# A change to a kernel

A Trainium2 kernel in raw Bass. Each change is traced through the code before it is run; then its result is given, and at the end why.

## The inputs

From the reference program:

~~~python
D_MODEL = 1024
BATCH = 1
SEQ = 512
DEPTH = 1
GDN_HEADS = 8
GDN_HEAD_DIM = 128
GDN_WIDTH = GDN_HEADS * GDN_HEAD_DIM
GDN_CHUNK = 64
CONV_K = 5
DIL_GROUPS = ((128, 1), (512, 4), (2048, 16))
DIL_N_GROUPS = 3
DIL_HEADS_PER_GROUP = 4
DIL_HEADS = DIL_N_GROUPS * DIL_HEADS_PER_GROUP
DIL_HEAD_DIM = 128
DIL_WIDTH = DIL_HEADS * DIL_HEAD_DIM
DIL_OUT_WIDTH = DIL_HEADS_PER_GROUP * DIL_HEAD_DIM
DIL_BLOCK = 64
REL_BUCKETS = 32
REL_MAX_DIST = 1024
D_FF = 4 * D_MODEL
EPS = 1e-6
NEG = -1e30
C_QA = 0
C_KA = C_QA + GDN_WIDTH
C_VA = C_KA + GDN_WIDTH
C_ZA = C_VA + GDN_WIDTH
C_AF = C_ZA + GDN_WIDTH
C_AB = C_AF + GDN_HEADS
C_BF = C_AB + GDN_HEADS
C_BB = C_BF + GDN_HEADS
C_QB = C_BB + GDN_HEADS
C_KB = C_QB + DIL_WIDTH
C_VB = C_KB + DIL_WIDTH
C_GA = C_VB + DIL_WIDTH
C_GB = C_GA + D_MODEL
IN_COLS = C_GB + D_MODEL
DEPTH_2 = 2
GRID_W = 64
ROPE_THETA = 10000.0
HEAD_DIM = 64
BLOCK = 128
WINDOW = 128
A_HEADS = 6
A_KV_HEADS = 2
B_HEADS = 6
B_KV_HEADS = 2
C_HEADS = 4
def setup_inputs(seed=0):
    out = dict(first_inputs(seed))
    for name, value in second_inputs(seed + 1).items():
        if name != "x":
            out[name + "_2"] = value
    return out
def setup_inputs(seed=0):
    import zlib
    import numpy as np
    out = dict(_drawn_inputs(seed))
    spreads = {}
    factors = {'norm_g_2': 8.0,
     'a_q_norm_2': 8.0,
     'a_k_norm_2': 8.0,
     'b_sink_2': 8.0,
     'c_q_norm_2': 8.0,
     'c_kv_norm_2': 8.0,
     'final_g_2': 2.668}
    for name, (base, spread) in spreads.items():
        noise = np.random.default_rng([zlib.crc32(name.encode()), seed]).standard_normal(out[name].shape)
        drawn = base * np.exp(spread * noise) if base else spread * noise
        out[name] = __import__('jax').numpy.asarray(drawn.astype(out[name].dtype))
    for name, factor in factors.items():
        out[name] = (out[name] * factor).astype(out[name].dtype)
    return out
~~~

## The kernel

This version passes the check below. Parts that the changes do not touch are left out, as marked.

~~~python
from contextlib import ExitStack
import math
import numpy as np
import concourse.bass as bass
from concourse import mybir
F32 = mybir.dt.float32
F32R = mybir.dt.float32r
ALU = mybir.AluOpType
ACT = mybir.ActivationFunctionType
AX = mybir.AxisListType.X
P = 128
S = 512
TT = S // P
D = 1024
KO = D // P
# ... lines 16 to 22 left out
LAYERS = 2
RAW_SLOTS = 3
SPLIT_SLOTS = 2
SLOT = KO * 256
BANKS = 8
# ... lines 28 to 44 left out
    for hf in range(2):
# ... lines 46 to 77 left out
    for at, rel, ok in ((0, o1, np.abs(o1) <= 64), (1024, o2 * 4, np.abs(o2) <= 64),
                        (1280, o2 * 4, (o2 % 4 == 0) & (np.abs(o2) <= 4 * 64))):
# ... lines 80 to 96 left out
def shape_constants():
    i = np.arange(P)
    row, col = i[:, None], i[None, :]
# ... lines 100 to 110 left out
    tabs = []
# ... lines 112 to 131 left out
def build(nc, xT, cols, base, gdnc, tabs, wgate, relb, sel, small, wts, out, scratch, old):
    subs = sub_list()
    offs = np.concatenate([[0], np.cumsum([P * k * n for _, _, k, n in subs])])
# ... lines 135 to 137 left out
    with ctx:
        def sb(name, shape):
            return ctx.enter_context(nc.sbuf_tensor(name, shape, F32))
        def sem(name):
            return ctx.enter_context(nc.semaphore(name))
        psum = [ctx.enter_context(nc.psum_tensor(f"bank{i}", [P, 512], F32)) for i in range(BANKS)]
# ... lines 144 to 149 stand in the diff
            def stage(self, s, barrier=True):
                i = STAGES.index(s)
                if i and self.who != "pool":
                    table[("end", STAGES[i - 1], self.who)] = (sems[STAGES[i - 1], self.who], self.n)
                self.sem, self.n = sems[s, self.who], 0
                for w in ("pe", "act", "dve"):
                    if i and barrier:
                        self.wait_ge(*at(("end", STAGES[i - 1], w)))
                if s == "zgate" and barrier:
                    self.wait_ge(*at(("end", "gdn", "pool")))
            def last(self):
                return self.sem, self.n
            def wait_ge(self, s, v):
                if v > self.seen.get(s.name, 0):
                    self.seen[s.name] = v
                    self.eng.wait_ge(s, v)
            def did(self, *labels, free=None):
                self.n += 1
                for l in labels:
                    assert l not in table, l
                    table[l] = (self.sem, self.n)
                if free:
                    frees.setdefault(free, []).append((self.sem, self.n))
                return self.sem, 1
        def at(label):
            if not known:
                return psum_sem, 0
            s, v = known[label]
            return byname[s], v
        byname = {s.name: s for s in sems.values()}
        psum_sem = sems["load", "pe"]
        XH = [ctx.enter_context(nc.sbuf_tensor(f"x_part{i}", [P, KO, S], F32R)) for i in range(2)]
# ... lines 182 to 184 left out
        BASE = sb("BASE", [P, 3 * P])
        COL = sb("COL", [P, NCOL])
        ident, ones, bones = (BASE[:, i * P:(i + 1) * P] for i in range(3))
        STAT = sb("STAT", [P, 8 * 64 + 1])
        def wk(at, *shape):
            n = int(np.prod(shape))
            v = WK[:, at:at + n]
            if len(shape) == 2:
                return v.rearrange("p (a b) -> p a b", b=shape[1])
            if len(shape) == 3:
                return v.rearrange("p (a b c) -> p a b c", b=shape[1], c=shape[2])
            return v
        def col(name, i=0, n=1):
            a = COLS[name][0] + i
            return COL[:, a:a + n]
        def parts(name, at, *shape):
            n = int(np.prod(shape))
            out = []
            for i in range(2):
                t = nc.alloc_sbuf_tensor_at(name=f"{name}{i}", shape=[P, *shape], dtype=F32R, offset=wk_base + 4 * (at + i * n))
                out.append(t)
            return out
        XT = wk(8192, KO, S)
        WS = parts("w_part", 0, SPLIT_SLOTS * SLOT)
# ... lines 209 to 220 left out
        out_done = sem("out_done")
# ... lines 222 to 234 left out
        def weights(chunk, c):
            i = next(i for i, (n, c0, k, m) in enumerate(subs) if n == chunk and c0 <= c < c0 + m)
            _, c0, k, n = subs[i]
            a = i % SPLIT_SLOTS * SLOT
            q["pe"].wait_ge(*at(("split", i)))
            return [w[:, a:a + k * n].rearrange("p (k n) -> p k n", n=n) for w in WS], c - c0, i
        first_after_gdn = next(i for i, x in enumerate(subs) if x[0] == "Z0")
        rounded = [0]
        def ahead(chunk=None, c=0, upto=None):
            act = q["act"]
            if upto is None:
                upto = next(i for i, (n, c0, k, m) in enumerate(subs) if n == chunk and c0 <= c < c0 + m) + SPLIT_SLOTS
                if upto < first_after_gdn + SPLIT_SLOTS:
                    upto = min(upto, first_after_gdn - 1)
            while rounded[0] <= min(upto, len(subs) - 1):
                i = rounded[0]
                _, _, k, n = subs[i]
                if i >= SPLIT_SLOTS:
                    act.wait_ge(*at(("subfree", i - SPLIT_SLOTS)))
                act.wait_ge(*at(("w", i)))
                act.eng.activation(WS[0][:, i % SPLIT_SLOTS * SLOT:i % SPLIT_SLOTS * SLOT + k * n],
                                   RAW[:, i % RAW_SLOTS * SLOT:i % RAW_SLOTS * SLOT + k * n], ACT.Copy).then_inc(*act.did(("hi", i)))
                rounded[0] += 1
        def used(i):
            table[("subfree", i)] = q["pe"].last()
        block = ctx.enter_context(nc.Block())
        q = {}
        def job(name, pool=range(BANKS)):
            pe = q["pe"]
            turn = turns.get(tuple(pool), 0)
            turns[tuple(pool)] = turn + 1
            bank = pool[turn % len(pool)]
            for s, v in old_frees.get(tenant.get(bank), []):
                pe.wait_ge(byname[s], v)
            if known and bank in tenant:
                assert tenant[bank] in old_frees, ("never freed", tenant[bank])
            tenant[bank] = name
            banks[name] = bank
            return psum[bank]
        turns, tenant = {}, {}
        def ps(name):
            return psum[old_banks.get(name, 0)]
        def fm(name, chunk, c0, src, bank=None, start=True, stop=True, need=None):
            pe = q["pe"]
            W, c, i = weights(chunk, c0)
            b = bank if bank is not None else job(name)
            kn = len(src[0])
            for k in range(kn):
                if need:
                    pe.wait_ge(*at(need(k)))
                for n, (w, x) in enumerate(((0, 0), (0, 1), (1, 0))):
                    mm = pe.eng.matmul(b[:, :], W[w][:, k, c:c + P], src[x][k], start=start and k == 0 and n == 0,
                                       stop=stop and k == kn - 1 and n == 2)
            mm.then_inc(*pe.did(*([("pe", name)] if stop else [])))
            used(i)
        def tm(bank, lo, chunk, c0, n, src, labels=()):
            pe = q["pe"]
            W, c, i = weights(chunk, c0)
            for k in range(KO):
                for j, (w, x) in enumerate(((0, 0), (1, 0), (0, 1))):
                    mm = pe.eng.matmul(bank[:, lo:lo + n], src[x](k), W[w][:, k, c:c + n], start=k == 0 and j == 0,
                                       stop=k == KO - 1 and j == 2)
            mm.then_inc(*pe.did(*labels))
            used(i)
# ... lines 299 to 308 stand in the diff
            b = job(nm)
            SQ = norm_mem(nm)[0]
            for k in range(n):
# ... lines 312 to 320 stand in the diff
                if k >= 4:
# ... lines 322 to 328 stand in the diff
            act.wait_ge(*act.last())
            act.eng.activation(RSB, RSB, ACT.Exp, scale=-0.5).then_inc(*act.did((nm, "rs")))
            if split:
                for k in range(KO):
                    act.wait_ge(*at((nm, "tmp", k)))
                    act.eng.activation(XH[0][:, k, :], norm_mem(nm)[2][:, k % 2, :], ACT.Copy).then_inc(*act.did((nm, "hi", k)))
        def dve_norm(nm, src, wcol, dst=None):
            dve = q["dve"]
            _, RSB, TMP = norm_mem(nm)
            dve.wait_ge(*at((nm, "rs")))
            def low(k):
                dve.wait_ge(*at((nm, "hi", k)))
                dve.eng.tensor_tensor(XH[1][:, k, :], TMP[:, k % 2, :], XH[0][:, k, :].bitcast(F32), ALU.subtract).then_inc(*dve.did((nm, "h", k)))
            for k in range(KO):
                if dst is None and k >= 2:
                    low(k - 2)
                    dve.wait_ge(*dve.last())
                o = dst[:, k, :] if dst is not None else TMP[:, k % 2, :]
                dve.eng.scalar_tensor_tensor(out=o, in0=src[:, k, :], scalar=col(wcol, k), in1=RSB,
                                             op0=ALU.mult, op1=ALU.mult).then_inc(*dve.did((nm, "tmp", k)))
            if dst is None:
                low(KO - 2)
                low(KO - 1)
# ... lines 352 to 357 left out
        VTOK = wk(22784, TT, HEADS, P)
        KTOK = wk(26880, TT, HEADS, P)
        OTOK = wk(30976, TT, HEADS, P)
# ... lines 361 to 368 left out
        WGS = parts("w_gate_part", 19200, KO, 32)
        GF = wk(19712, S)
        def load_pe():
# ... lines 372 to 377 left out
            for k in range(KO):
                pe.wait_ge(*at(("n1", "h", k)))
                for j, (w, x) in enumerate(((0, 0), (1, 0), (0, 1))):
                    mm = pe.eng.matmul(b[0:32, :], WGS[w][:, k, :], HTS[x][k], start=k == 0 and j == 0, stop=k == KO - 1 and j == 2)
            mm.then_inc(*pe.did(("pe", "gatesT")))
        def gates_turn_pe():
# ... lines 384 to 386 left out
            for t in range(TT):
                mm = pe.eng.transpose(b[:, t * 32:(t + 1) * 32], GF[0:32, t * P:(t + 1) * P], ident[0:32, 0:32])
            mm.then_inc(*pe.did(("pe", "gates")))
        def gates_sum_pe():
# ... lines 391 to 394 left out
            for t in range(TT):
# ... lines 396 to 398 left out
                mm = pe.eng.matmul(b[:, 64 + t * 16:64 + t * 16 + 16], ones, Gg[:, t, :], start=True, stop=True)
# ... lines 400 to 476 left out
        def qkv_pe():
# ... lines 478 to 485 left out
            def turn(c):
                for i in range(4):
# ... lines 488 to 490 left out
                    for t in range(TT):
                        mm = pe.eng.transpose(b[:, t * P:(t + 1) * P], dst_tile(c, i)[:, t * P:(t + 1) * P], ident)
# ... lines 493 to 538 left out
                    act.eng.activation(SQ2[:, i, :], dst_tile(c, i), ACT.Square).then_inc(*act.did(("sq", c, i)))
# ... lines 540 to 597 left out
                    .then_inc(*dve.did(("scaled", c, i), *([("ktile", c, i)] if c >= 2 else [])))
        T_, U_, P_, A_, QM_ = range(5)
# ... lines 600 to 881 left out
        OBT = parts("ob_part", 22784, 4, S)
        QB = wk(26880, 3, S)
        KB = wk(28416, 3, S)
        VB = wk(29952, TT, 3 * P)
        LG = wk(31488, 2, 768)
        PT = wk(33024, 2, 768)
# ... lines 888 to 894 left out
        def dil_pe():
# ... lines 896 to 934 left out
            for hh in range(4):
# ... lines 936 to 958 left out
                bs = [job(("bv", hh, t)) for t in range(TT)]
# ... lines 960 to 997 left out
                    A.activation(BR[:, lo:lo + n], ps(("bias", hh, j))[:, 0:n], ACT.Copy).then_inc(*act.did(free=("bias", hh, j)))
# ... lines 999 to 1046 left out
        def dil_dve():
# ... lines 1048 to 1063 left out
                V.tensor_scalar(DST[:, n, 1:2], DST[:, n, 0:1], -1.0, None, ALU.mult).then_inc(*dve.did(("nm", n)))
            def scaled(n):
                dve.wait_ge(*at(("pr", n)))
                V.reciprocal(DRI[:, n:n + 1], DST[:, n, 2:3]).then_inc(*dve.did())
                dve.wait_ge(*dve.last())
                V.tensor_scalar(LG[:, n % 2, :], LG[:, n % 2, :], DRI[:, n:n + 1], None, ALU.mult).then_inc(*dve.did(("pn", n)))
            def out(n):
                hh, r = divmod(n, 4)
                dve.wait_ge(*at(("pe", ("ob", n))))
                hi, lo = (strided(x[:, hh, :])[:, r, :] for x in OBT)
# ... lines 1074 to 1122 left out
        def merge_dve():
# ... lines 1124 to 1126 left out
            for half in range(2):
# ... lines 1128 to 1132 left out
                for i in range(4):
                    dve.wait_ge(*at(("pe", ("WB", half, i))))
                    dve.wait_ge(*at(("sg", half, 1, i)))
                    V.tensor_tensor(SG[:, i, :], ps(("WB", half, i))[:, :], SG[:, i, :], ALU.mult).then_inc(*dve.did(free=("WB", half, i)))
                    dve.wait_ge(*dve.last())
                    V.tensor_tensor(TM[:, i, :], TM[:, i, :], SG[:, i, :], ALU.add).then_inc(*dve.did(("mg", half, 1, i)))
                for i in range(4):
                    dve.wait_ge(*at(("mgh", half, i)))
                    V.tensor_tensor(MG[1][:, 4 * half + i, :], TM[:, i, :], MG[0][:, 4 * half + i, :].bitcast(F32), ALU.subtract)\
                        .then_inc(*dve.did(("mgl", 4 * half + i)))
        Y = wk(14592, KO, S)
        def res_act(nm, jobs):
            act = q["act"]
# ... lines 1146 to 1164 stand in the diff
            for i in range(KO):
# ... lines 1166 to 1181 stand in the diff
        Y2 = wk(30976, KO, S)
        def ff_pe(hf):
# ... lines 1184 to 1190 stand in the diff
                    for i in range(4):
                        fm(("f2", hf, 4 * half + i), f"F2{hf}{half}{kb}", i * P, [[x[:, kb * KO + k, :] for k in range(KO)] for x in FT],
                           bank=bs[i], start=kb == 0, stop=kb == 1, need=lambda k: ("fl", hf, kb * KO + k))
        def ff_act(hf):
            act = q["act"]
            act.stage(f"ff{hf + 1}")
            for j in range(HF):
                act.wait_ge(*at(("relu", hf, j)))
                act.eng.activation(FT[0][:, j, :], RL[:, j % 4, :], ACT.Square).then_inc(*act.did(("fh", hf, j)))
# ... lines 1200 to 1205 left out
        def ff_dve(hf):
            dve = q["dve"]
            V = dve.eng
            dve.stage(f"ff{hf + 1}")
            def low(j):
                r = RL[:, j % 4, :]
                dve.wait_ge(*at(("fh", hf, j)))
                V.tensor_tensor(r, r, r, ALU.mult).then_inc(*dve.did())
                dve.wait_ge(*dve.last())
# ... lines 1215 to 1221 stand in the diff
            for k in range(KO):
                dve.wait_ge(*at(("pe", ("f2", hf, k))))
                if hf:
                    V.tensor_tensor(Y2[:, k, :], ps(("f2", hf, k))[:, :], Y2[:, k, :], ALU.add).then_inc(*dve.did(("y2", k), free=("f2", hf, k)))
                else:
                    V.tensor_copy(Y2[:, k, :], ps(("f2", hf, k))[:, :]).then_inc(*dve.did(free=("f2", hf, k)))
        def ffn_pe():
# ... lines 1229 to 1243 stand in the diff
        UQ = SMALL[:, 0:768].rearrange("p (k n) -> p k n", k=2)
        UKV = SMALL[:, 768:1280]
        LST = wk(36864, 256)
        QKF = wk(15360, 8, S)
        CQ = wk(19456, 4, S)
        CK = wk(21504, 4, S)
# ... lines 1250 to 1255 stand in the diff
        LGP = SQL
        SC_A, SC_C = 64 ** -0.5, 96 ** -0.5
        def attention_heads():
            out = []
            for kind in range(2):
                for t in range(3):
                    for o in range(2):
                        h = t + 3 * o
                        out.append((QKF[64 * o:64 * o + 64, 4 * kind + t, :], QKF[64 * o:64 * o + 64, 4 * kind + 3, :],
                                    (2 * kind + o) * 64, kind * 384 + h * 64, SC_A, "AB"[kind], h))
            for h in range(4):
                out.append((CQ[0:96, h, :], CK[0:96, h, :], 256 + 64 * h, 768 + 64 * h, SC_C, "C", h))
# ... lines 1268 to 1270 left out
        PTB = wk(14336, 2, S)
        def residual(l):
            return lambda k: [at(("residual", l, k))]
        def lay_pe(l):
# ... lines 1275 to 1290 stand in the diff
                pe.wait_ge(*at((L, "qn", i)))
                b = job((L, "rot", i))
                E.matmul(b[:, :], tab("ra") if i < 4 else tab("rb"), QKF[:, i, :], start=True, stop=True).then_inc(*pe.did(("pe", (L, "rot", i))))
            for i in range(4):
                fm((L, "C", i), f"L{l}C", i * P, HTS)
            for label in [(L, "csq", i) for i in range(3)]:
                pe.wait_ge(*at(label))
            b = job((L, "css", 0))
            E.matmul(b[:, :], ones, SQL[:, 0, :], start=True, stop=False)
            E.matmul(b[:, :], ones[0:64, :], SQL[0:64, 1, :], start=False, stop=True).then_inc(*pe.did(("pe", (L, "css", 0))))
# ... lines 1301 to 1308 left out
            def gates(g):
                bs = [job((L, "G", g, t)) for t in range(TT)]
# ... lines 1311 to 1341 left out
            def turn(n, t):
                tb = job((L, "pt", n, t), TURN_BANKS)
                pe.wait_ge(*at((L, "p", n, t)))
                for j in range(len(kts(heads[n][5], t))):
                    mm = E.transpose(tb[:, j * P:(j + 1) * P], LGP[:, t, j * P:(j + 1) * P], ident)
                mm.then_inc(*pe.did(("pe", (L, "pt", n, t))))
            def av(n, t):
# ... lines 1349 to 1354 left out
                for j, k in enumerate(ks):
                    mm = E.matmul(ob[:, t * 64:(t + 1) * 64], PTB[:, t % 2, j * P:(j + 1) * P], VT2[:, k, vc:vc + 64], start=j == 0, stop=j == len(ks) - 1)
# ... lines 1357 to 1366 left out
            for j in range(KO):
                b = job((L, "mt", j))
                pe.wait_ge(*at((L, "otm")))
                for t in range(TT):
# ... lines 1371 to 1392 stand in the diff
                act.wait_ge(*at(("pe", (L, "ass", i))))
                A.activation(RSL[:, i, :], ps((L, "ass", i))[:, :], ACT.Ln, bias=col("eps"), scale=1.0 / 64).then_inc(*act.did(free=(L, "ass", i)))
# ... lines 1395 to 1415 stand in the diff
                act.wait_ge(*at((L, "anorm")))
                A.activation(RSL[:, i, :], ps((L, "css", i))[:, :], ACT.Ln, bias=col("eps"), scale=1.0 / m).then_inc(*act.did(free=(L, "css", i)))
            act.wait_ge(*act.last())
            for i in range(2):
# ... lines 1420 to 1426 stand in the diff
                A.activation(CQ[0:96, h, :], ps((L, "uq", h))[0:96, :], ACT.Copy).then_inc(*act.did((L, "cqc", h), free=(L, "uq", h)))
            for h in range(4):
                act.wait_ge(*at(("pe", (L, "uk", h))))
                A.activation(CK[0:64, h, :], ps((L, "uk", h))[0:64, :], ACT.Copy).then_inc(*act.did(free=(L, "uk", h)))
            for t in range(TT):
                act.wait_ge(*at(("pe", (L, "uv", t))))
                A.activation(VT2[:, t, 256:512], ps((L, "uv", t))[:, 0:256], ACT.Copy).then_inc(*act.did(free=(L, "uv", t)))
            for g in range(2):
# ... lines 1435 to 1441 stand in the diff
            steps = len(heads) * TT
            for i in range(steps + 2):
                if i < steps:
# ... lines 1445 to 1451 left out
                    w = P * (4 if kind != "B" else 2 if t in (0, 3) else 3)
                    src = LGB[:, t, 0:w] if kind == "B" else ps((L, "l", n, t))[:, 0:w]
                    A.activation(LGP[:, t, 0:w], src, ACT.Exp, bias=LST[:, 8 * (n % 2) + 4 + t:8 * (n % 2) + 5 + t], scale=sc,
                                 accum_out=LST[:, 16 + 4 * (n % 2) + t:17 + 4 * (n % 2) + t])\
                        .then_inc(*act.did((L, "p", n, t), **(dict(free=(L, "l", n, t)) if kind != "B" else {})))
                    if t == TT - 1 and kind == "B":
                        A.activation(LST[:, 32 + 4 * (n % 2):36 + 4 * (n % 2)], LST[:, 8 * (n % 2) + 4:8 * (n % 2) + 8], ACT.Exp,
                                     bias=col("sink", 6 * l + h)).then_inc(*act.did((L, "esink", n)))
                if i >= 2 and i % 2 == 0:
# ... lines 1461 to 1470 stand in the diff
                e.wait_ge(*at((L, "av", *((n, t - 2) if t >= 2 else (n - 1, t + 2)))))
            w = P * (4 if heads[n][5] != "B" else 2 if t in (0, 3) else 3)
            dst, src = PTB[:, t % 2, 0:w], ps((L, "pt", n, t))[:, 0:w]
            ins = e.eng.activation(dst, src, ACT.Copy) if e.who == "act" else e.eng.tensor_copy(dst, src)
            ins.then_inc(*e.did((L, "ptc", n, t), free=(L, "pt", n, t)))
        LGB = CL.rearrange("p a b -> p (a b)")[:, 0:12 * P].rearrange("p (a b) -> p a b", b=3 * P)
        def lay_dve(l):
# ... lines 1478 to 1486 stand in the diff
                g = col("aqn" if i < 3 else "akn", l)
# ... lines 1488 to 1493 stand in the diff
                V.tensor_tensor(dst[0:m], dst[0:m], c[0:m], ALU.mult).then_inc(*dve.did())
                dve.wait_ge(*dve.last())
                V.tensor_tensor(dst[0:m], dst[0:m], tmp[0:m], ALU.add).then_inc(*dve.did(*lab))
            for i in range(4):
                dve.wait_ge(*at(("pe", (L, "ass", i))))
# ... lines 1499 to 1504 stand in the diff
                g = col("cqn", 2 * l + i) if i < 2 else col("ckvn", l)
                V.scalar_tensor_tensor(out=CL[0:m, i, :], in0=CL[0:m, i, :], scalar=g[0:m], in1=RSL[0:m, i // 2, :], op0=ALU.mult, op1=ALU.mult)\
                    .then_inc(*dve.did((L, "cl", i)))
            dve.wait_ge(*at((L, "krc")))
            rope(CL[:, 3, :], (L, "krot"), tab("cc"), tab("cs"), SQL[:, 3, :], 96, None, [])
            dve.wait_ge(*dve.last())
            for h in range(4):
                V.tensor_copy(CK[64:96, h, :], CL[64:96, 3, :]).then_inc(*dve.did())
# ... lines 1513 to 1518 left out
            def maximum(n, t):
# ... lines 1520 to 1528 left out
                src = ps((L, "l", n, t))[:, 0:w]
                if kind == "B":
# ... lines 1531 to 1535 left out
                    src = LGB[:, t, 0:w]
                V.tensor_reduce(mx, src, AX, ALU.max).then_inc(*dve.did(**({} if kind == "B" else dict(free=(L, "l", n, t)))))
# ... lines 1538 to 1541 left out
                    V.tensor_scalar(nm, mx, -1.0, None, ALU.mult).then_inc(*dve.did((L, "nm", n, t)))
                else:
                    V.tensor_scalar(nm, mx, -sc, None, ALU.mult).then_inc(*dve.did((L, "nm", n, t)))
            def finish(n):
# ... lines 1546 to 1557 left out
                for t in range(TT):
                    V.scalar_tensor_tensor(out=OTM[:, t, oc:oc + 64], in0=ps((L, "o", n))[:, t * 64:(t + 1) * 64], scalar=ri[:, t:t + 1],
                                           in1=GTM[:, t, oc:oc + 64], op0=ALU.mult, op1=ALU.mult)\
                        .then_inc(*dve.did(*([(L, "otm")] if n == len(heads) - 1 and t == TT - 1 else []), **(dict(free=(L, "o", n)) if t == TT - 1 else {})))
            for i in range(steps + 6):
                if i < steps:
                    maximum(*divmod(i, TT))
                if i % 2 == 1 and 0 <= i - 2 < steps:
                    ptcopy(dve, L, *divmod(i - 2, TT))
                if i >= 5 and (i - 5) % TT == TT - 1:
# ... lines 1568 to 1579 stand in the diff
            sp = Queue(eng, "sp")
            eng.dma_start(COL[:, :], cols).then_inc(const_in, 16)
            for i in range(KO // 2):
                eng.dma_start(XT[:, 2 * i:2 * i + 2, :], xT.rearrange("(k p) s -> p k s", p=P)[:, 2 * i:2 * i + 2, :]).then_inc(x_in[i], 16)
# ... lines 1584 to 1586 left out
            for i, (_, _, k, n) in enumerate(subs):
# ... lines 1588 to 1590 left out
                src = wts[int(offs[i]):int(offs[i + 1])].rearrange("(p n) -> p n", p=P)
# ... lines 1592 to 1595 left out
        def _(eng):
# ... lines 1597 to 1611 left out
        def _(eng):
# ... lines 1613 to 1619 left out
            proj_act()
            ff_act(0)
            ff_act(1)
            ffn_act()
# ... lines 1624 to 1632 stand in the diff
            load_dve()
            qkv_dve()
            gdn_dve()
            zg_dve()
# ... lines 1637 to 1646 left out
        def _(eng):
            q["pool"] = pool = Queue(eng, "pool")
            def low(i):
                _, _, k, n = subs[i]
                pool.wait_ge(*at(("hi", i)))
                raw = RAW[:, i % RAW_SLOTS * SLOT:i % RAW_SLOTS * SLOT + k * n]
                hi, lo = (w[:, i % SPLIT_SLOTS * SLOT:i % SPLIT_SLOTS * SLOT + k * n] for w in WS)
                eng.tensor_tensor(lo, raw, hi.bitcast(F32), ALU.subtract).then_inc(w_split, 1)
            for i in range(first_after_gdn):
                low(i)
            gdn_pool()
# ... lines 1658 to 1663 stand in the diff
SHAPES = dict(xT=(D, S), cols=(P, NCOL), base=(P, 3 * P), gdnc=(P, 18 * P), tabs=(P, NTAB), wgate=(P, KO * 32),
              relb=(BUCKETS + 1, 12), sel=(BUCKETS + 1, 1536), small=(LAYERS, P, 1280))
def make_program(new):
    old = None
    for _ in range(2):
        nc = new()
        n = sum(P * k * w for _, k, w in chunk_list())
        t = {k: nc.dram_tensor(k, s, F32, kind="ExternalInput").ap() for k, s in {**SHAPES, "wts": (n,)}.items()}
        out = nc.dram_tensor("out", (D, S), F32, kind="ExternalOutput").ap()
# ... lines 1673 to 1675 left out
def lay_out(x, rel_bias, ln_mix_pre, w_in, conv_w, a_log_f, a_log_b, dt_bias_f, dt_bias_b, norm_a, w_branch_a, w_branch_b,
            w_out, ln_mix_post, ln_mlp_pre, w_ff1, w_ff2, ln_mlp_post, norm_g_2, w_in_2, a_q_norm_2, a_k_norm_2, b_sink_2,
            c_q_norm_2, c_kv_norm_2, c_w_uq_2, c_w_ukv_2, w_out_2, final_g_2):
    A = np.asarray
# ... lines 1680 to 1687 left out
    get = {}
# ... lines 1689 to 1700 left out
        for nm, c in (("q", C_QB), ("k", C_KB), ("v", C_VB)):
# ... lines 1702 to 1736 left out
    base, gdnc, tabs = shape_constants()
# ... lines 1738 to 1744 left out
    return dict(xT=np.ascontiguousarray(A(x)[0].T), cols=cols, base=base, gdnc=gdnc, tabs=tabs, wgate=tiled(w_in[:, C_AF:C_QB]).reshape(P, KO * 32),
                relb=np.concatenate([A(rel_bias), np.ones((1, 12), np.float32)], 0), sel=bias_selectors(), small=small, wts=wts)
# ... lines 1747 to 1753 left out
~~~

## The check

Each version is built for the chip and then run in the instruction-level simulator with its race detector on. The run must end, and the outputs must be finite and agree with the reference within bounds. A version can fail by a data race, a semaphore race, a deadlock, NaN or inf, wrong values, a read of memory that it has not written, or a refusal by the build. The simulator fills memory that was never written with NaN and refuses most reads of bytes that still belong to an earlier tile.

## Change 1, to the kernel above

~~~diff
--- before.py
+++ after.py
@@ -144,6 +144,8 @@
         STAGES = ["load", "qkv", "gdn", "zgate", "dil", "merge", "proj", "ff1", "ff2", "lay0", "lay1"]
         sems = {(s, e): sem(f"{s}_{e}_done") for s in STAGES for e in ("pe", "act", "dve")}
         sems["gdn", "pool"] = sem("gdn_pool_done")
+        sems["proj", "pool"] = sem("proj_pool_done")
+        sems["ff2", "pool"] = sem("ff2_pool_done")
         class Queue:
             def __init__(self, eng, who):
                 self.eng, self.who, self.seen, self.n = eng, who, {}, 0
@@ -299,10 +301,9 @@
         HTS = [[x[:, k, :] for k in range(KO)] for x in XH]
         def tokens(t):
             return [lambda k, x=x: x[:, k, t * P:(t + 1) * P] for x in XH]
-        NORM_AT = dict(load=(14592, 16640, 17152), proj=(12288, 35072, 35584), ff2=(12288, 35072, 35584),
-                       lay=(12288, 14336, 29696), final=(12288, 14336, 29696))
+        NORM_AT = dict(load=(14592, 16640, 17152), proj=(12288, 35072, 35584), ff2=(12288, 35072, 35584), final=(12288, 14336, 29696))
         def norm_mem(nm):
-            a, b, c = NORM_AT[{"n1": "load", "npost": "proj", "nmlp": "proj", "npost2": "ff2", "nf": "final"}.get(nm, "lay")]
+            a, b, c = NORM_AT[{"n1": "load", "npost": "proj", "npost2": "ff2", "nf": "final"}[nm]]
             return wk(a, 4, S), wk(b, S), wk(c, 2, S)
         def pe_norm(nm, n=KO):
             pe = q["pe"]
@@ -312,9 +313,68 @@
                 pe.wait_ge(*at((nm, "sq", k)))
                 pe.eng.matmul(b[:, :], ones, SQ[:, k % 4, :], start=k == 0, stop=k == n - 1)\
                     .then_inc(*pe.did((nm, "sqused", k), *([("pe", nm)] if k == n - 1 else [])))
+        def ln_ready():
+            act = q["act"]
+            act.eng.activation(STAT[:, 512:513], col("one"), ACT.Ln).then_inc(*act.did())
+        LATE_AT = dict(nmlp=(35584, 36096, 36608), lay=(25600, 27648, 14336))
+        def late_mem(nm):
+            a, b, c = LATE_AT["nmlp" if nm == "nmlp" else "lay"]
+            n = 1 if nm == "nmlp" else 4
+            return wk(a, n, S), wk(b, S), wk(c, S)
+        def late_high(nm, k, src, wcol, need):
+            act = q["act"]
+            act.wait_ge(*need)
+            act.eng.activation(XH[0][:, k, :], src[:, k, :], ACT.Copy, scale=col(wcol, k)).then_inc(*act.did((nm, "hi", k)))
+        def late_low(nm, k, src, wcol):
+            dve = q["dve"]
+            dve.wait_ge(*at((nm, "hi", k)))
+            dve.eng.scalar_tensor_tensor(out=XH[1][:, k, :], in0=src[:, k, :], scalar=col(wcol, k), in1=XH[0][:, k, :].bitcast(F32),
+                                         op0=ALU.mult, op1=ALU.subtract).then_inc(*dve.did((nm, "h", k)))
+        def late_square(nm, k, src):
+            act = q["act"]
+            SQ, ACC, _ = late_mem(nm)
+            n = 1 if nm == "nmlp" else 4
+            if k > n:
+                act.wait_ge(*at((nm, "added", k - n)))
+            dst = ACC if k == 0 else SQ[:, k % n, :]
+            act.eng.activation(dst, src[:, k, :], ACT.Square).then_inc(*act.did((nm, "sq", k)))
+        def late_add(nm, k):
+            dve = q["dve"]
+            SQ, ACC, _ = late_mem(nm)
+            dve.wait_ge(*at((nm, "sq", k)))
+            if k > 1:
+                dve.wait_ge(*at((nm, "added", k - 1)))
+            dve.eng.tensor_tensor(ACC, ACC, SQ[:, k % (1 if nm == "nmlp" else 4), :], ALU.add).then_inc(*dve.did((nm, "added", k)))
+        def late_sum(nm):
+            pe = q["pe"]
+            ACC = late_mem(nm)[1]
+            b = job(nm)
+            pe.wait_ge(*at((nm, "sq", 0)))
+            pe.wait_ge(*at((nm, "added", KO - 1)))
+            pe.eng.matmul(b[:, :], ones, ACC, start=True, stop=True).then_inc(*pe.did(("pe", nm)))
+        def late_scale(nm):
+            act = q["act"]
+            RSB = late_mem(nm)[2]
+            act.wait_ge(*at(("pe", nm)))
+            act.eng.activation(RSB, ps(nm)[:, :], ACT.Ln, bias=col("eps"), scale=1.0 / D).then_inc(*act.did(free=nm))
+            act.wait_ge(*act.last())
+            act.eng.activation(RSB, RSB, ACT.Exp, scale=-0.5).then_inc(*act.did((nm, "rs")))
+        def fm2(names, chunk, c0, src, need):
+            pe = q["pe"]
+            W, c, i = weights(chunk, c0)
+            bs = [job(n) for n in names]
+            for k in range(len(src[0])):
+                pe.wait_ge(*at(need(k)))
+                for j, b in enumerate(bs):
+                    for n, (w, x) in enumerate(((0, 0), (0, 1), (1, 0))):
+                        mm = pe.eng.matmul(b[:, :], W[w][:, k, c + j * P:c + (j + 1) * P], src[x][k], start=k == 0 and n == 0,
+                                           stop=k == len(src[0]) - 1 and n == 2)
+            mm.then_inc(*pe.did(*[("pe", n) for n in names]))
+            used(i)
         def act_norm(nm, src, need=lambda k: (), n=KO, split=False, before_sum=lambda: None):
             act = q["act"]
             SQ, RSB, _ = norm_mem(nm)
+            ln_ready()
             for k in range(n):
                 for done in need(k):
                     act.wait_ge(*done)
@@ -322,7 +382,6 @@
                     act.wait_ge(*at((nm, "sqused", k - 4)))
                 act.eng.activation(SQ[:, k % 4, :], src[:, k, :], ACT.Square).then_inc(*act.did((nm, "sq", k)))
             before_sum()
-            act.eng.activation(STAT[:, 512:513], col("one"), ACT.Ln).then_inc(*act.did())
             act.wait_ge(*at(("pe", nm)))
             act.eng.activation(RSB, ps(nm)[:, :], ACT.Ln, bias=col("eps"), scale=1.0 / D)\
                 .then_inc(*act.did(free=nm))
@@ -1146,19 +1205,26 @@
             def copy(k):
                 act.wait_ge(*at(("pe", jobs[k])))
                 act.eng.activation(Y[:, k, :], ps(jobs[k])[:, :], ACT.Copy).then_inc(*act.did((nm, "y", k), free=jobs[k]))
-                if k % 2:
+                if k % 2 and k < KO - 1:
                     ahead(f"WO{k // 4}", (k - 1) % 4 * P)
                 return [act.last()]
             act_norm(nm, Y, need=copy)
+        def res_pool():
+            pool = q["pool"]
+            RSB = norm_mem("npost")[1]
+            pool.wait_ge(*at(("npost", "rs")))
+            for k in range(KO):
+                pool.eng.tensor_tensor(Y[:, k, :], Y[:, k, :], RSB, ALU.mult).then_inc(*pool.did(("npost", "scaled", k)))
         def res_dve(nm, wcol):
             dve = q["dve"]
             V = dve.eng
-            RSB = norm_mem(nm)[1]
-            dve.wait_ge(*at((nm, "rs")))
             for k in range(KO):
-                V.scalar_tensor_tensor(out=Y[:, k, :], in0=Y[:, k, :], scalar=col(wcol, k), in1=RSB, op0=ALU.mult, op1=ALU.mult).then_inc(*dve.did())
-                dve.wait_ge(*dve.last())
-                V.tensor_tensor(XT[:, k, :], XT[:, k, :], Y[:, k, :], ALU.add).then_inc(*dve.did((nm, "x", k)))
+                dve.wait_ge(*at((nm, "scaled", k)))
+                V.scalar_tensor_tensor(out=XT[:, k, :], in0=Y[:, k, :], scalar=col(wcol, k), in1=XT[:, k, :], op0=ALU.mult, op1=ALU.add)\
+                    .then_inc(*dve.did((nm, "x", k)))
+                if k:
+                    late_low("nmlp", k - 1, XT, "ln_mlp_pre")
+            late_low("nmlp", KO - 1, XT, "ln_mlp_pre")
         def proj_pe():
             pe = q["pe"]
             pe.stage("proj", barrier=False)
@@ -1166,16 +1232,22 @@
                 fm(("wo", i), f"WO{i // 4}", i % 4 * P, [[x[:, k, :] for k in range(KO)] for x in MG],
                    need=lambda k: ("mgl", k))
             pe_norm("npost")
-            pe_norm("nmlp")
         def proj_act():
             q["act"].stage("proj")
             res_act("npost", [("wo", k) for k in range(KO)])
-            act_norm("nmlp", XT, need=lambda k: [at(("npost", "x", k))], split=True)
+            ahead("WO1", 2 * P)
+            for k in range(KO):
+                late_high("nmlp", k, XT, "ln_mlp_pre", at(("npost", "x", k)))
+            for k in range(KO):
+                late_square("nmlp", k, XT)
+            ln_ready()
+            late_scale("nmlp")
         def proj_dve():
             q["dve"].stage("proj")
             q["dve"].wait_ge(*at("x1"))
             res_dve("npost", "ln_mix_post")
-            dve_norm("nmlp", XT, "ln_mlp_pre")
+            for k in range(1, KO):
+                late_add("nmlp", k)
         HF = FF // P // 2
         FT = parts("f_part", 14592, HF, S)
         RL = wk(12288, 4, S)
@@ -1184,7 +1256,13 @@
             pe = q["pe"]
             pe.stage(f"ff{hf + 1}", barrier=False)
             for j in range(HF):
-                fm(("f1", hf, j), f"F1{(hf * HF + j) // 4}", j % 4 * P, HTS, need=lambda k: ("nmlp", "h", k))
+                if hf == 0 and j < 2:
+                    if j:
+                        fm2([("f1", 0, 0), ("f1", 0, 1)], "F10", 0, HTS, lambda k: ("nmlp", "h", k))
+                    continue
+                fm(("f1", hf, j), f"F1{(hf * HF + j) // 4}", j % 4 * P, HTS)
+                if hf == 0 and j == 2:
+                    late_sum("nmlp")
             for half in range(2):
                 bs = [job(("f2", hf, 4 * half + i)) for i in range(4)]
                 for kb in range(2):
@@ -1215,7 +1293,9 @@
                 V.tensor_tensor(FT[1][:, j, :], r, FT[0][:, j, :].bitcast(F32), ALU.subtract).then_inc(*dve.did(("fl", hf, j)))
             for j in range(HF):
                 dve.wait_ge(*at(("pe", ("f1", hf, j))))
-                V.tensor_scalar(RL[:, j % 4, :], ps(("f1", hf, j))[:, :], 0.0, None, ALU.max).then_inc(*dve.did(("relu", hf, j), free=("f1", hf, j)))
+                dve.wait_ge(*at(("nmlp", "rs")))
+                V.scalar_tensor_tensor(out=RL[:, j % 4, :], in0=ps(("f1", hf, j))[:, :], scalar=0.0, in1=late_mem("nmlp")[2],
+                                       op0=ALU.max, op1=ALU.mult).then_inc(*dve.did(("relu", hf, j), free=("f1", hf, j)))
                 if j:
                     low(j - 1)
             low(HF - 1)
@@ -1229,15 +1309,28 @@
             pe_norm("npost2")
         def ffn_act():
             act_norm("npost2", Y2, need=lambda k: [at(("y2", k))])
+            for k in range(KO):
+                late_high(("lay0", "n"), k, XT, "norm_g0", at(("residual", 0, k)))
+            for k in range(KO):
+                late_square(("lay0", "n"), k, XT)
+        def ffn_pool():
+            pool = q["pool"]
+            RSB = norm_mem("npost2")[1]
+            pool.wait_ge(*at(("npost2", "rs")))
+            for k in range(KO):
+                pool.eng.tensor_tensor(Y2[:, k, :], Y2[:, k, :], RSB, ALU.mult).then_inc(*pool.did(("npost2", "scaled", k)))
         def ffn_dve():
             dve = q["dve"]
             V = dve.eng
-            RSB = norm_mem("npost2")[1]
-            dve.wait_ge(*at(("npost2", "rs")))
             for k in range(KO):
-                V.scalar_tensor_tensor(out=Y2[:, k, :], in0=Y2[:, k, :], scalar=col("ln_mlp_post", k), in1=RSB, op0=ALU.mult, op1=ALU.mult).then_inc(*dve.did())
-                dve.wait_ge(*dve.last())
-                V.tensor_tensor(XT[:, k, :], XT[:, k, :], Y2[:, k, :], ALU.add).then_inc(*dve.did(("residual", 0, k)))
+                dve.wait_ge(*at(("npost2", "scaled", k)))
+                V.scalar_tensor_tensor(out=XT[:, k, :], in0=Y2[:, k, :], scalar=col("ln_mlp_post", k), in1=XT[:, k, :], op0=ALU.mult, op1=ALU.add)\
+                    .then_inc(*dve.did(("residual", 0, k)))
+                if k:
+                    late_low(("lay0", "n"), k - 1, XT, "norm_g0")
+            late_low(("lay0", "n"), KO - 1, XT, "norm_g0")
+            for k in range(1, KO):
+                late_add(("lay0", "n"), k)
         TABS = wk(31744, NTAB)
         tab = lambda n: TABS[:, TAB[n][0]:TAB[n][0] + TAB[n][1]]
         SMALL = wk(35584, 2 * 384 + 512)
@@ -1250,6 +1343,8 @@
         VT2 = wk(23552, TT, 512)
         GTM = wk(25600, TT, D)
         OTM = GTM
+        MIX = parts("mix_part", 15360, KO, S)
+        RSC = LST[:, 208:212]
         CL = wk(29696, 4, S)
         SQL = wk(12288, 4, S)
         RSL = CQ
@@ -1275,16 +1370,23 @@
             pe = q["pe"]
             E = pe.eng
             L = f"lay{l}"
-            pe_norm((L, "n"))
             pe.stage(L, barrier=False)
-            for nm in "AB":
-                for i in range(4):
-                    fm((L, nm, i), f"L{l}{nm}", i * P, HTS, need=lambda k: ((L, "n"), "h", k))
-                if nm == "A":
-                    for i in range(4):
-                        pe.wait_ge(*at((L, "asq", i)))
-                        b = job((L, "ass", i))
-                        E.matmul(b[:, :], bones, SQL[:, i, :], start=True, stop=True).then_inc(*pe.did(("pe", (L, "ass", i))))
+            fm2([(L, "A", 0), (L, "A", 1)], f"L{l}A", 0, HTS, lambda k: ((L, "n"), "h", k))
+            fm((L, "A", 2), f"L{l}A", 2 * P, HTS)
+            late_sum((L, "n"))
+            b = job((L, "rsc"))
+            ACC = late_mem((L, "n"))[1]
+            for t in range(TT):
+                mm = E.matmul(b[:, t:t + 1], ACC[:, t * P:(t + 1) * P], ones[:, 0:1], start=True, stop=True)
+            mm.then_inc(*pe.did(("pe", (L, "rsc"))))
+            fm((L, "A", 3), f"L{l}A", 3 * P, HTS)
+            fm((L, "B", 0), f"L{l}B", 0, HTS)
+            for i in range(4):
+                pe.wait_ge(*at((L, "asq", i)))
+                b = job((L, "ass", i))
+                E.matmul(b[:, :], bones, SQL[:, i, :], start=True, stop=True).then_inc(*pe.did(("pe", (L, "ass", i))))
+            for i in range(1, 4):
+                fm((L, "B", i), f"L{l}B", i * P, HTS)
             pe.wait_ge(*at("tabs"))
             pe.wait_ge(*at(("small", l)))
             for i in range(8):
@@ -1371,22 +1473,24 @@
                     mm = E.transpose(b[:, t * P:(t + 1) * P], OTM[:, t, j * P:(j + 1) * P], ident)
                 mm.then_inc(*pe.did(("pe", (L, "mt", j))))
             for i in range(KO):
-                fm((L, "O", i), f"L{l}O{i // 4}", i % 4 * P, HTS, need=lambda k: (L, "mix", k))
+                fm((L, "O", i), f"L{l}O{i // 4}", i % 4 * P, [[x[:, k, :] for k in range(KO)] for x in MIX], need=lambda k: (L, "mix", k))
         def lay_act(l):
             act = q["act"]
             A = act.eng
             L = f"lay{l}"
-            act_norm((L, "n"), XT, need=residual(l), split=True)
             act.stage(L)
             if l == 0:
                 act.eng.dma_start(TABS, tabs).then_inc(tabs_in, 16)
             act.eng.dma_start(SMALL, small[l]).then_inc(small_in[l], 16)
+            ln_ready()
+            late_scale((L, "n"))
+            act.wait_ge(*at(("pe", (L, "rsc"))))
+            A.activation(RSC, ps((L, "rsc"))[:, 0:TT], ACT.Ln, bias=col("eps"), scale=1.0 / D).then_inc(*act.did(free=(L, "rsc")))
+            act.wait_ge(*act.last())
+            A.activation(RSC, RSC, ACT.Exp, scale=-0.5).then_inc(*act.did())
             for i in range(4):
-                act.wait_ge(*at(("pe", (L, "A", i))))
-                act.wait_ge(*at(("pe", (L, "n"))))
-                A.activation(SQL[:, i, :], ps((L, "A", i))[:, :], ACT.Square).then_inc(*act.did((L, "asq", i)))
-                act.wait_ge(*act.last())
-                A.activation(QKF[:, i, :], ps((L, "A", i))[:, :], ACT.Copy).then_inc(*act.did((L, "ac", i), free=(L, "A", i)))
+                act.wait_ge(*at((L, "ac", i)))
+                A.activation(SQL[:, i, :], QKF[:, i, :], ACT.Square).then_inc(*act.did((L, "asq", i)))
                 if i % 2:
                     ahead(f"L{l}A", (i - 1) * P)
             for i in range(4):
@@ -1395,21 +1499,14 @@
             act.wait_ge(*act.last())
             for i in range(4):
                 A.activation(RSL[:, i, :], RSL[:, i, :], ACT.Exp, scale=-0.5).then_inc(*act.did((L, "ars", i)))
-            for i in range(4):
-                act.wait_ge(*at(("pe", (L, "B", i))))
-                A.activation(QKF[:, 4 + i, :], ps((L, "B", i))[:, :], ACT.Copy).then_inc(*act.did((L, "qn", 4 + i), free=(L, "B", i)))
-                if i % 2:
-                    ahead(f"L{l}B", (i - 1) * P)
+            ahead(f"L{l}B", 0)
+            ahead(f"L{l}B", 2 * P)
             for i, m in enumerate((P, 64, P)):
-                act.wait_ge(*at(("pe", (L, "C", i))))
                 act.wait_ge(*at((L, "ropes")))
-                A.activation(SQL[0:m, i, :], ps((L, "C", i))[0:m, :], ACT.Square).then_inc(*act.did((L, "csq", i)))
-                act.wait_ge(*act.last())
-                A.activation(CL[0:m, i, :], ps((L, "C", i))[0:m, :], ACT.Copy).then_inc(*act.did((L, "ccp", i), free=(L, "C", i)))
+                act.wait_ge(*at((L, "ccp", i)))
+                A.activation(SQL[0:m, i, :], CL[0:m, i, :], ACT.Square).then_inc(*act.did((L, "csq", i)))
                 if i == 1:
                     ahead(f"L{l}C", 0)
-            act.wait_ge(*at(("pe", (L, "C", 3))))
-            A.activation(CL[0:96, 3, :], ps((L, "C", 3))[0:96, :], ACT.Copy).then_inc(*act.did((L, "krc"), free=(L, "C", 3)))
             ahead(f"L{l}C", 256)
             for i, m in enumerate((192, 128)):
                 act.wait_ge(*at(("pe", (L, "css", i))))
@@ -1420,7 +1517,7 @@
                 A.activation(RSL[:, i, :], RSL[:, i, :], ACT.Exp, scale=-0.5).then_inc(*act.did((L, "crs", i)))
             for t in range(TT):
                 act.wait_ge(*at(("pe", (L, "V", t))))
-                A.activation(VT2[:, t, 0:256], ps((L, "V", t))[:, 0:256], ACT.Copy).then_inc(*act.did(free=(L, "V", t)))
+                A.activation(VT2[:, t, 0:256], ps((L, "V", t))[:, 0:256], ACT.Copy, scale=RSC[:, t:t + 1]).then_inc(*act.did(free=(L, "V", t)))
             ahead(f"L{l}V", 0)
             for h in range(4):
                 act.wait_ge(*at(("pe", (L, "uq", h))))
@@ -1435,7 +1532,7 @@
                 ahead(f"L{l}G{g}", 0)
                 for t in range(TT):
                     act.wait_ge(*at(("pe", (L, "G", g, t))))
-                    A.activation(GTM[:, t, g * 512:(g + 1) * 512], ps((L, "G", g, t))[:, :], ACT.Silu).then_inc(*act.did(free=(L, "G", g, t)))
+                    A.activation(GTM[:, t, g * 512:(g + 1) * 512], ps((L, "G", g, t))[:, :], ACT.Silu, scale=RSC[:, t:t + 1]).then_inc(*act.did(free=(L, "G", g, t)))
                 ahead(f"L{l}G{g}", 256)
             A.activation(LST[:, 192:204], col("sink", 0, 12), ACT.Copy).then_inc(*act.did((L, "ready_act")))
             act.wait_ge(*at((L, "ready")))
@@ -1461,10 +1558,18 @@
                     ptcopy(act, L, *divmod(i - 2, TT))
             for j in range(KO):
                 act.wait_ge(*at(("pe", (L, "mt", j))))
-                A.activation(XH[0][:, j, :], ps((L, "mt", j))[:, :], ACT.Copy).then_inc(*act.did((L, "mixh", j)))
-            for g in range(2):
-                for c in (0, 256):
-                    ahead(f"L{l}O{g}", c)
+                A.activation(MIX[0][:, j, :], ps((L, "mt", j))[:, :], ACT.Copy).then_inc(*act.did((L, "mixh", j)))
+            if l < LAYERS - 1:
+                ln = (f"lay{l + 1}", "n")
+                for k in range(KO):
+                    late_high(ln, k, XT, f"norm_g{l + 1}", at(("residual", l + 1, k)))
+                    late_square(ln, k, XT)
+                    if k % 2:
+                        ahead(f"L{l}O{k // 4}", (k - 1) % 4 * P)
+            else:
+                for g in range(2):
+                    for c in (0, 256):
+                        ahead(f"L{l}O{g}", c)
         def ptcopy(e, L, n, t):
             e.wait_ge(*at(("pe", (L, "pt", n, t))))
             if t >= 2 or n:
@@ -1478,9 +1583,16 @@
             dve = q["dve"]
             V = dve.eng
             L = f"lay{l}"
-            dve_norm((L, "n"), XT, f"norm_g{l}")
             dve.stage(L)
-            dve.wait_ge(*at("tabs"))
+            RSB = late_mem((L, "n"))[2]
+            dve.wait_ge(*at(((L, "n"), "rs")))
+            def scaled(dst, nm, m, *labels):
+                dve.wait_ge(*at(("pe", nm)))
+                V.tensor_tensor(dst[0:m], ps(nm)[0:m, :], RSB[0:m], ALU.mult).then_inc(*dve.did(*labels, free=nm))
+            for i in range(4):
+                scaled(QKF[:, i, :], (L, "A", i), P, (L, "ac", i))
+            for i in range(2):
+                scaled(QKF[:, 4 + i, :], (L, "B", i), P, (L, "qn", 4 + i))
             for i in range(4):
                 dve.wait_ge(*at((L, "ac", i)))
                 dve.wait_ge(*at((L, "ars", i)))
@@ -1488,6 +1600,9 @@
                 V.scalar_tensor_tensor(out=QKF[:, i, :], in0=QKF[:, i, :], scalar=g, in1=RSL[:, i, :], op0=ALU.mult, op1=ALU.mult)\
                     .then_inc(*dve.did((L, "qn", i)))
             table[(L, "anorm")] = (dve.sem, dve.n)
+            for i in range(2, 4):
+                scaled(QKF[:, 4 + i, :], (L, "B", i), P, (L, "qn", 4 + i))
+            dve.wait_ge(*at("tabs"))
             def rope(dst, rot, c, s, tmp, m, rel, lab):
                 dve.wait_ge(*at(("pe", rot)))
                 V.tensor_tensor(tmp[0:m], ps(rot)[0:m, :], s[0:m], ALU.mult).then_inc(*dve.did(free=rot))
@@ -1499,6 +1614,8 @@
             for i in range(8):
                 rope(QKF[:, i, :], (L, "rot", i), tab("ac" if i < 4 else "bc"), tab("asn" if i < 4 else "bs"), SQL[:, i % 4, :], P, None,
                      [(L, "ropes")] if i == 7 else [])
+            for i, m in enumerate((P, 64, P, 96)):
+                scaled(CL[:, i, :], (L, "C", i), m, (L, "krc") if i == 3 else (L, "ccp", i))
             for i, m in enumerate((P, 64, P)):
                 dve.wait_ge(*at((L, "ccp", i)))
                 dve.wait_ge(*at((L, "crs", i // 2)))
@@ -1568,12 +1685,20 @@
                     finish((i - 5) // TT)
             for j in range(KO):
                 dve.wait_ge(*at((L, "mixh", j)))
-                V.tensor_tensor(XH[1][:, j, :], ps((L, "mt", j))[:, :], XH[0][:, j, :].bitcast(F32), ALU.subtract)\
+                V.tensor_tensor(MIX[1][:, j, :], ps((L, "mt", j))[:, :], MIX[0][:, j, :].bitcast(F32), ALU.subtract)\
                     .then_inc(*dve.did((L, "mix", j), free=(L, "mt", j)))
+            nl = (f"lay{l + 1}", "n")
             for k in range(KO):
                 dve.wait_ge(*at(("pe", (L, "O", k))))
                 V.tensor_tensor(XT[:, k, :], ps((L, "O", k))[:, :], XT[:, k, :], ALU.add)\
                     .then_inc(*dve.did(("residual", l + 1, k), free=(L, "O", k)))
+                if k and l < LAYERS - 1:
+                    late_low(nl, k - 1, XT, f"norm_g{l + 1}")
+                    if k > 1:
+                        late_add(nl, k - 1)
+            if l < LAYERS - 1:
+                late_low(nl, KO - 1, XT, f"norm_g{l + 1}")
+                late_add(nl, KO - 1)
         OUT = wk(15360, KO, S)
         @block.sync
         def _(eng):
@@ -1624,9 +1749,10 @@
             lay_act(0)
             lay_act(1)
             act_norm("nf", XT, need=residual(LAYERS))
-            act.wait_ge(*at(("nf", "tmp", KO - 1)))
-            eng.dma_start(out.rearrange("(k p) s -> p k s", p=P), OUT).then_inc(out_done, 16)
-            eng.wait_ge(out_done, 16)
+            for k in range(KO):
+                act.wait_ge(*at(("nf", "tmp", k)))
+                eng.dma_start(out.rearrange("(k p) s -> p k s", p=P)[:, k, :], OUT[:, k, :]).then_inc(out_done, 16)
+            eng.wait_ge(out_done, 16 * KO)
         @block.vector
         def _(eng):
             q["dve"] = Queue(eng, "dve")
@@ -1658,6 +1784,12 @@
             table["end", "gdn", "pool"] = pool.last()
             pool.wait_ge(*pool.last())
             for i in range(first_after_gdn, len(subs)):
+                if subs[i][:2] == ("F10", 256):
+                    pool.stage("proj", barrier=False)
+                    res_pool()
+                if subs[i][:2] == ("L0A", 256):
+                    pool.stage("ff2", barrier=False)
+                    ffn_pool()
                 low(i)
     names = lambda t: {k: (s.name, v) for k, (s, v) in t.items()}
     return names(table), banks, {k: [(s.name, v) for s, v in x] for k, x in frees.items()}
~~~

### Trace

1. The diff, in order.
- Two semaphores, `sems["proj","pool"]` and `sems["ff2","pool"]`.
- `NORM_AT` loses `lay`; `nmlp` and `(lay,"n")` move to `LATE_AT`.
- New helpers `ln_ready`, `late_*`, `fm2`. In `act_norm` the dummy Ln on STAT col 512 moves ahead of the squares.
- proj: Pool scales Y; DVE does one fused add into XT; `late_high`/`late_low` fill XH unscaled; the last `ahead` moves.
- ff: `fm2` for f1 0 and 1, `late_sum` after j=2, relu times RSB.
- ffn: the same with Pool on Y2, and lay0's XH, squares and adds.
- lay: MIX at 15360, RSC in LST 208:212, PSUM evacuation of A, B, C by DVE times RSB, V and G scaled by RSC, lay1's norm work inside lay0's tail.
- Output in 8 DMAs; Pool stages inserted before F10/256 and L0A/256.

2. Addresses, in floats of WK. nmlp: SQ 35584–36096, ACC 36096–36608, RSB 36608–37120. During ff, RL is 12288–14336, FT 14592–30976, Y2 30976–35072, and npost2's RSB 35072–35584. Nothing printed overlaps the nmlp RSB until SMALL (35584–36864) and LST (36864–37120). SMALL's DMA follows `act.stage(L)`, which waits for the DVE end of ff2, after the last relu. Closed.

3. The lay set: SQ 25600–27648, ACC 27648–28160, RSB 14336–14848. For lay0 the squares land in FT[1] (22784–30976). `act_norm("npost2")` has waited all `("y2",k)`, hence every f2 matmul. For lay1 they land in OTM (25600–29696). `late_square` follows `("residual",1,k)`, which needs O k, issued after all `mt` transposes; matmuls complete in order. The Silu writes to GTM come after the PE's reads of ACC, through `("pe",(L,"G",..))`. RSB is last read by `scaled` C3; PTB at 14336 is written in the head loop, which depends on the later `ready` handshake. Closed.

4. Slots of `late_square`. n=4: k=0 to ACC, 1..3 to SQ 1..3, k=4 to SQ 0 (fresh), k=5 to SQ 1 after `added 1`, k=7 to SQ 3 after `added 3`. n=1: k=1 to SQ 0, k=2 waits `added 1`, k=7 waits `added 6`. `late_add(1)` waits sq 1, which covers ACC from sq 0; later adds wait for their predecessor. In lay0's tail ACT at k=5 wants `added 1`, issued by DVE at its k=2. No cycle.

5. Pool in proj. Does Pool stall something that npost needs? It does low(F10/0), then waits `("npost","rs")`. `ahead("WO1",0)` at k=5 rounds F10/0 after subfree of WO1/0, independent of Pool's scaling. All WO splits precede. After rs, ACT runs `ahead("WO1",256)`: F10/256 waits subfree(WO1/256), its RAW slot needs the split of WO1/0, done. Then Pool scales, DVE adds, ACT writes hi, DVE writes lo. Pool's write of Y follows ACT's squares, ordered by the later rs. Closed.

6. `late_sum("nmlp")` sits in PE's ff1 and ACT waits for it inside proj. PE enters ff1 with `barrier=False`, recording proj's end before f1. f1 0..2 need only F10/0 and F10/256, both available. Banks: wo 0..7 take eight, npost reuses wo0's, f1 0,1,2 and nmlp reuse wo1..wo4's, all freed by the Y copies. Then rs lets ACT leave proj and DVE's barrier open. `fm2` emits both labels on the last matmul, so both banks are complete then.

7. Pool in ffn: it waits `("npost2","rs")` before low(L0A/256). f2's splits all precede L0A. PE now needs L0A/256 for `(L,"A",2)` before `late_sum`, so before any `ac`; ACT's `ahead(L0A,0)` comes only after `ac 1`. Is hi(L0A/256) issued earlier? For lay1 yes: `ahead("L0O1",256)` at k=7 reaches L1A/256. For lay0 it rests on the left-out `ahead` calls of `ff_act`; calls for both halves of F2111 would reach exactly L0A/256. Not decidable from the printed lines; left open with no fault shown.

8. PE order in lay: A0,A1 | A2 | n | rsc | A3 | B0 | ass 0..3 | B1..B3. B0 needs L B/0, rounded by `ahead(A,0)` at i=1 after `ac 1`, which needs only rs and A1. Eight default banks: A0,A1,A2,n,rsc,A3,B0,ass0; ass1..3 take A0..A2's, freed by DVE `scaled`; B1 takes n's, B2 rsc's, freed by ACT. DVE wants B1 before `ars`; PE reaches B1 after the asq waits, which need only `ac`. ACT's `ahead(A,256)` rounds B/256 once A3 is used. `ahead(B,256)` waits B3, whose bank was A3's, freed. No cycle.

9. Overwrites in lay. DVE rescales QKF i after `ars i`, after ACT's asq reads. B's values reach rope through `qn`, rot, `("pe",rot)`. CL is reread under `ccp`/`krc`; the rescale waits `crs`. SQL as rope scratch follows `ars`; csq waits `ropes`. RSC: Exp, then later `act.wait_ge(*act.last())` before the V scale, so the same-engine read is covered; the Trainium skill's ScalarE accumulator example shows such an operand needs that.

10. Arithmetic. rs is per token and positive, so relu(W·gx)·rs equals relu of the normed product. `late_low` computes g·x minus hi. rsc: ACC token columns as stationary, ones as moving, gives tokens on partitions; each start touches only its own column with no accumulation across, so PSUM's bit clearing is harmless. V and G rows are tokens, matching RSC[:, t]. C row 3 uses 96 rows as before. Values agree.

11. MIX: 15360–19456 over QKF and 19456–23552 over CQ, CK. Writers follow `mt`, after `otm`, after all logits. lay1's DVE writes to QKF follow `dve.stage`, with PE's end of lay0 including O 7. XH is rewritten only after O k, so after the V and G reads. OUT at 15360 follows nf's rs, hence every residual. XT in place per k: squares of nmlp end before the ff barriers. Closed.

12. Legality. `scalar_tensor_tensor` has one PSUM input. Pool touches only SBUF. The ACT scale is a [P,1] operand, which the skill's ScalarE page allows. Output: eight DMAs share `out_done`, and the only wait is 128, the full total, so partial counts cannot mislead it.

13. `ln_ready` at the head of `act_norm("n1")` reads `col("one")` earlier. Is COL already waited by ACT? SP's COL DMA signals `const_in`; ACT's wait is in left-out lines, perhaps before `act_norm`, perhaps in `before_sum`. If the latter, the read would race with the load. Undecidable from printed lines.

14. Weighing: every printed chain closes. Two places rest on unseen lines: COL's wait for n1 (a race or unwritten read if absent) and L0A/256 being rounded in ff2 (deadlock if absent). Neither is shown to fail. The riskiest new access that closes is lay1's squares over OTM, closed by `act.wait_ge(*need)` on `residual` in `late_high`. The forecast is a pass.

Verdict before the run: it passes the check (chance of passing: 76 in 100).

### Result

The version passed the check. It also gave the right result on a Trainium2 chip.

## Why change 1 passed

A near version deadlocked:

~~~text
DeadlockException: Deadlock detected!
simulate(): machine quiescent with 55 timeline(s) still parked — deadlock:
  core 0 I-12667: parked on SemWait { wait: SyncWait { sync_type: semaphore, id: 129, ant_name: Some("lay0_dve_done"), wait_mode: sem_ge_imm, wait_value: Some(1), wait_reg: None }, receive_overhead_ns: 8 }
  core 0 I-15382: parked on SemWait { wait: SyncWait { sync_type: semaphore, id: 125, ant_name: Some("ff2_act_done"), wait_mode: sem_ge_imm, wait_value: Some(59), wait_reg: None }, receive_overhead_ns: 11 }
[cut]
~~~

From that version to this one:

~~~diff
--- before.py
+++ after.py
@@ -1330,4 +1330,6 @@
                     late_low(("lay0", "n"), k - 1, XT, "norm_g0")
             late_low(("lay0", "n"), KO - 1, XT, "norm_g0")
+            for k in range(1, KO):
+                late_add(("lay0", "n"), k)
         TABS = wk(31744, NTAB)
         tab = lambda n: TABS[:, TAB[n][0]:TAB[n][0] + TAB[n][1]]
@@ -1584,7 +1586,4 @@
             dve.stage(L)
             RSB = late_mem((L, "n"))[2]
-            if l == 0:
-                for k in range(1, KO):
-                    late_add((L, "n"), k)
             dve.wait_ge(*at(((L, "n"), "rs")))
             def scaled(dst, nm, m, *labels):
~~~

The easiest place to break is the four-slot square buffer of lay0's norm. In `ffn_act`, still counted on `ff2_act_done`, `late_square` runs k=0..7. From k=5 it waits for `(nm, "added", k - n)`, so k=5 waits for `added 1`. DVE must therefore issue at least adds 1 to 3 before it waits for ACT to finish ff2.

`dve.stage(L)` is that wait: `self.wait_ge(*at(("end", STAGES[i - 1], w)))` includes ACT's end of ff2. The passing version puts `for k in range(1, KO): late_add(("lay0", "n"), k)` at the end of `ffn_dve`, ahead of the stage. The adds then count on ff2's DVE semaphore. Add k needs only square k and the add before it, and square k waits for no add later than k - 4.

The near version issued them after `dve.stage(L)`. Its message shows the two halves of the cycle: a wait for `lay0_dve_done` at 1, likely ACT at k=5 wanting the first add, and a wait for `ff2_act_done` at 59, likely the DVE barrier wanting ACT's last square. The message names the waiting engine for neither. The rule comes from the code: a stage barrier may not precede work that the previous stage still awaits. The passing version also gave the right result on the chip.

The trace in hindsight. The forecast was right. Step 4 came closest: it found that k=5 wants `added 1`, but tested the cycle only in "lay0's tail", where lay1's adds interleave with the residuals. It never placed lay0's adds against `dve.stage(L)`, which is where the near version hung; the pass was reached without closing the main risk. Steps 7 and 13 rested on left-out lines. The pass settles both for this version: L0A/256 is rounded in time, and the earlier `col("one")` read is not caught as a race or an unwritten read.

To carry over. When a ring-buffered producer on one engine waits for a consumer on another, and the engines meet at stage barriers, place each consumer instruction against its engine's barrier and check that the barrier does not await the producer's blocked tail.
